# A change to a kernel

A Trainium2 kernel in Tile. Each change is traced through the code before it is run; then its result is given, and at the end why.

## The inputs

From the reference program:

~~~python
D_MODEL = 1024
BATCH = 1
SEQ = 1024
DEPTH = 1
D_MIX = D_MODEL
ATTN_WIDTH = D_MIX // 2
HEAD_DIM = 64
N_HEADS = ATTN_WIDTH // HEAD_DIM
CONV_WIDTH = D_MIX - ATTN_WIDTH
CONV_GROUPS = CONV_WIDTH // HEAD_DIM
CONV_K = 31
D_IN = 3 * ATTN_WIDTH + N_HEADS + 2 * CONV_WIDTH
D_FF = int(math.ceil((8 * D_MODEL / 3) / 256) * 256)
Q_BLOCK = 128
N_MOD = 6
EPS = 1e-6
kernel_name = "fox_conformer_hymba_adaln_trunk"
_drawn_inputs = setup_inputs
def setup_inputs(seed: int = 0) -> dict:
    key = jax.random.key(seed)
    ks = jax.random.split(key, 24)
    f32 = jnp.float32
    L, D = DEPTH, D_MODEL
    def nrm(k, shape, s):
        return jax.random.normal(k, shape, f32) * s
    x = jax.random.normal(ks[0], (BATCH, SEQ, D), f32)
    c = jax.random.normal(ks[1], (BATCH, D), f32)
    w_in = jnp.concatenate([
        nrm(ks[2], (L, D, 3 * ATTN_WIDTH), D ** -0.5),
        nrm(ks[3], (L, D, N_HEADS), 0.5 * D ** -0.5),
        nrm(ks[4], (L, D, 2 * CONV_WIDTH), D ** -0.5),
    ], axis=-1)
    b_f = 2.5 + 0.5 * jax.random.normal(ks[5], (L, N_HEADS), f32)
    conv_w = nrm(ks[6], (L, CONV_K, CONV_WIDTH), CONV_K ** -0.5)
    conv_b = nrm(ks[7], (L, CONV_WIDTH), 0.01)
    conv_ln_g = 1.0 + nrm(ks[8], (L, CONV_WIDTH), 0.05)
    conv_ln_b = nrm(ks[9], (L, CONV_WIDTH), 0.01)
    w_o = nrm(ks[10], (L, D_MIX, D), D_MIX ** -0.5)
    w_ffn_in = nrm(ks[11], (L, D, 2 * D_FF), D ** -0.5)
    w_ffn_out = nrm(ks[12], (L, D_FF, D), D_FF ** -0.5)
    mix_pre_g = 1.0 + nrm(ks[13], (L, D), 0.05)
    mix_post_g = 1.0 + nrm(ks[14], (L, D), 0.05)
    ffn_pre_g = 1.0 + nrm(ks[15], (L, D), 0.05)
    ffn_post_g = 1.0 + nrm(ks[16], (L, D), 0.05)
    ada_w = nrm(ks[17], (L, D, N_MOD * D), 0.5 * D ** -0.5)
    ada_b = nrm(ks[18], (L, N_MOD * D), 0.01)
    return {"x": x, "c": c, "w_in": w_in, "b_f": b_f, "conv_w": conv_w, "conv_b": conv_b,
            "conv_ln_g": conv_ln_g, "conv_ln_b": conv_ln_b, "w_o": w_o,
            "w_ffn_in": w_ffn_in, "w_ffn_out": w_ffn_out,
            "mix_pre_g": mix_pre_g, "mix_post_g": mix_post_g,
            "ffn_pre_g": ffn_pre_g, "ffn_post_g": ffn_post_g,
            "ada_w": ada_w, "ada_b": ada_b}
def setup_inputs(seed=0):
    import zlib
    import numpy as np
    out = dict(_drawn_inputs(seed))
    spreads = {}
    factors = {'conv_b': 8.0,
     'conv_ln_g': 3.939,
     'conv_ln_b': 34.732,
     'mix_pre_g': 3.01,
     'mix_post_g': 3.767,
     'ffn_pre_g': 2.845,
     'ffn_post_g': 4.234,
     'ada_b': 3.682}
    for name, (base, spread) in spreads.items():
        noise = np.random.default_rng([zlib.crc32(name.encode()), seed]).standard_normal(out[name].shape)
        drawn = base * np.exp(spread * noise) if base else spread * noise
        out[name] = __import__('jax').numpy.asarray(drawn.astype(out[name].dtype))
    for name, factor in factors.items():
        out[name] = (out[name] * factor).astype(out[name].dtype)
    return out
~~~

## The kernel

This version passes the check below. Parts that the changes do not touch are left out, as marked.

~~~python
from contextlib import ExitStack
import concourse.bass as bass
import concourse.tile as tile
from concourse import mybir
from concourse.masks import make_identity
from concourse._compat import with_exitstack
F32 = mybir.dt.float32
F32R = mybir.dt.float32r
BF16 = mybir.dt.bfloat16
AF = mybir.ActivationFunctionType
ALU = mybir.AluOpType
PSUM = bass.MemoryType.PSUM
DRAM = bass.MemoryType.DRAM
P = 128
S = 1024
D = 1024
NK = D // P
NT = S // P
# ... lines 19 to 39 left out
):
# ... lines 41 to 48 left out
    def pool(name, bufs=1, side=None, space=None):
# ... lines 50 to 65 left out
    wst = ctx.enter_context(tc.tile_pool(name="wst", bufs=2))
# ... lines 67 to 115 left out
    def rows(r0, n, src):
        d = vrows[r0 : r0 + n, :] if r0 < C_FP else vrows2[r0 - C_FP : r0 - C_FP + n, :]
        (nc.gpsimd if 0 else nc.scalar).dma_start(d, src[0].rearrange("(r q) -> r q", q=P))
# ... lines 119 to 145 left out
    xhat = stp.tile([P, NT, D], F32, name="xhat", bufs=1)
    ss = cst.tile([P, NT], F32, name="ss")
    rstd = cst.tile([P, NT], F32, name="rstd")
    def rstd_of(dst, src, n):
        nc.gpsimd.tensor_scalar(dst, src, 1.0 / n, EPS, ALU.mult, ALU.add)
# ... lines 151 to 158 left out
    def x_scale(t):
        xt = xts.pop(t)
        if str(t) in '124':
# ... lines 162 to 172 left out
    def ada_sc(dst, src, m, j, pre0):
        nc.vector.scalar_tensor_tensor(
            dst, src, ab1[:, m * 8 + j : m * 8 + j + 1], vT[:, pre0 + j : pre0 + j + 1], ALU.add, ALU.mult)
    def ada_sh(dst, src, m, j):
        nc.vector.tensor_tensor(dst, src, vT[:, C_AB + m * 8 + j : C_AB + m * 8 + j + 1], ALU.add)
# ... lines 178 to 196 left out
    def ada_turn(j):
        acc, na = aacc.pop(j)
        w, npe = aw.pop(j), int('40100000'[j])
# ... lines 200 to 207 left out
    def ada_cols(pl, accs, engs):
# ... lines 209 to 217 left out
        for i in range(2 * NK):
            load(i + LP2)
            acc, wi = accs[i], w.pop(i)
            if engs[i] == "D":
                ada_acc(wi, acc)
            else:
# ... lines 224 to 230 left out
                while n > 1:
# ... lines 232 to 259 left out
    WT = 4 * 264
    def split(raw, hi, lo, eng):
        nc.scalar.copy(hi, raw)
        eng.tensor_tensor(lo, raw, hi.bitcast(F32), ALU.subtract)
    def wload(src, a, n, eng, pl=None):
        if pl is None:
            raw = wst.tile([P, WT], F32, tag="raw", name="raw", bufs=2)
            hi = wst.tile([P, WT], F32R, tag="whi", name="whi", bufs=2)
            lo = wst.tile([P, WT], F32R, tag="wlo", name="wlo", bufs=2)
        else:
            raw, hi, lo = [
                pl.tile([P, a * n], dt, name=nm) for nm, dt in (("raw1", F32), ("whi1", F32R), ("wlo1", F32R))]
        nc.sync.dma_start(raw[:, : a * n].rearrange("p (a n) -> p a n", n=n), src)
        split(raw[:, : a * n], hi[:, : a * n], lo[:, : a * n], eng)
        v = lambda t: t[:, : a * n].rearrange("p (a n) -> p a n", n=n)
        return v(hi), v(lo)
    def mm3(ps, sh, sl, mh, ml, first, last):
        nc.tensor.matmul(ps, sh, mh, start=first, stop=False)
        nc.tensor.matmul(ps, sh, ml, start=False, stop=False)
        nc.tensor.matmul(ps, sl, mh, start=False, stop=last)
    def rcopy(dst, src):
        nc.sync.dma_start(dst.bitcast(F32) if dst.dtype == F32R else dst,
                          src.bitcast(F32) if src.dtype == F32R else src)
# ... lines 283 to 290 left out
    def pump(n):
        for _ in range(min(n, len(pool_work))):
            pool_work.pop(0)()
# ... lines 294 to 297 left out
    def proj(col0, use, nxt=None):
        ahead(col0, lambda: wcol(col0))
        w = ready.pop(col0)
# ... lines 301 to 309 left out
    def tick(us):
        due[0] += us
        while due[0] >= 1.36:
# ... lines 313 to 353 left out
    def conv_pair(cb, u):
# ... lines 355 to 357 left out
        N, M = S // 2, CK // 2
        pa, pb = [psI.tile([P, 512], F32, tag="cs", name="csum", bufs=2) for _ in range(2)]
        sm = cvp.tile([P, N + M - 1], F32, tag="csm", name="csm", bufs=1)
# ... lines 361 to 370 left out
        later(v.tensor_tensor, sm, at(1, N + M - 1), at(2, N + M - 1), ALU.add)
# ... lines 372 to 374 left out
        for i in range(M):
            later(v.scalar_tensor_tensor, pb, sm[:, i : i + N - 1], cwn[:, cb, i : i + 1], pb, ALU.mult, ALU.add)
        later(v.scalar_tensor_tensor, acc[:, 1 : S - 1 : 2], sm[:, M : M + N - 1], w(CK - 1), pb, ALU.mult, ALU.subtract)
# ... lines 378 to 395 left out
    def g_load(i):
        col0 = (CG0, CV0)[i]
        graw[i] = wst.tile([P, WT], F32, tag="raw", name="raw", bufs=2)
        nc.sync.dma_start(graw[i][:, :D].rearrange("p (a n) -> p a n", n=P), w_in_v[:, :, col0 : col0 + P])
    def g_split(i):
        raw = graw.pop(i)
        hi = wst.tile([P, WT], F32R, tag="whi", name="whi", bufs=2)
        lo = wst.tile([P, WT], F32R, tag="wlo", name="wlo", bufs=2)
        split(raw[:, :D], hi[:, :D], lo[:, :D], nc.gpsimd if str(i) in '8' else nc.vector)
# ... lines 405 to 412 left out
    def h_scale(a, h):
        h32 = h32s[a, h] = stp.tile([P, 512], F32, tag="h32", name="h32", bufs=3)
        nc.scalar.activation(
            h32, tps.pop((a, h)), AF.Identity, bias=bcol[:, 0, a : a + 1], scale=acol[:, 0, a : a + 1])
    def h_split(a, h):
        split(h32s.pop((a, h)), hTh[:, a, HF[h]], hTl[:, a, HF[h]], nc.gpsimd)
# ... lines 419 to 444 left out
    def vw(g, z):
        n = 256 + (0 if g else NH)
        def f():
            if z == 0:
                raw = wst.tile([P, WT], F32, tag="raw", name="raw", bufs=2)
                hi = wst.tile([P, WT], F32R, tag="whi", name="whi", bufs=2)
                lo = wst.tile([P, WT], F32R, tag="wlo", name="wlo", bufs=2)
            else:
                raw, hi, lo = [vxp.tile([P, 4 * n], dt, name=f"{nm}{g}")
                               for nm, dt in (("vraw", F32), ("vhi", F32R), ("vlo", F32R))]
            v = lambda t: t[:, : 4 * n].rearrange("p (a n) -> p a n", n=n)
            nc.sync.dma_start(v(raw)[:, :, :256], w_in_v[:, 4 * z : 4 * z + 4, V0 + g * 256 : V0 + (g + 1) * 256])
            if g == 0:
                nc.sync.dma_start(v(raw)[:, :, 256:], w_in_v[:, 4 * z : 4 * z + 4, F0 : F0 + NH])
            split(raw[:, : 4 * n], hi[:, : 4 * n], lo[:, : 4 * n], WENG)
# ... lines 460 to 468 left out
    vv = vp.tile([P, NT, NH, 2, HD], F32R, name="vv")
# ... lines 470 to 478 left out
    ff = lsp.tile([P, NT, NH], F32, name="ff")
    zrow = lsp.tile([NH, 512], F32, name="zrow")
    nc.vector.memset(zrow, 0.0)
    def fgate():
        lt = lsp.tile([P, NT * NH], F32, name="lt")
        le = lsp.tile([P, NT * NH], F32, name="le")
        lu = lsp.tile([P, NT * NH], F32, name="lu")
        lw = lsp.tile([P, NT * NH], F32, name="lw")
# ... lines 487 to 508 left out
    for g in range(2):
# ... lines 510 to 514 left out
        ws = [ready.pop(("v", g, z)) for z in range(2)]
        for t in range(NT):
# ... lines 517 to 523 left out
            for a in range(NK):
                wh, wl = ws[a // 4]
# ... lines 526 to 551 left out
    def kq(pr, after=lambda: None):
# ... lines 553 to 623 left out
    def ada_step2():
        n = ASCH.pop(0)
# ... lines 626 to 643 left out
    def norm_step():
        for _ in range(LS):
            if nt[0] < NT:
                normed.append(conv_norm(nt[0]))
                nt[0] += 1
        while len(normed) > (LS if nt[0] < NT else 0):
            conv_silu(*normed.pop(0))
# ... lines 651 to 659 left out
    def nck0_tile():
        nck0.append(wst.tile([P, WT], F32, tag="raw", name="raw", bufs=2)[:, :S])
# ... lines 662 to 666 left out
    while normed or nt[0] < NT:
# ... lines 668 to 799 left out
    def w_o_work():
        tags = "raw,whi,wlo".split(",")
        raws = []
        def load(i):
            if i < NK:
                n, c = divmod(i, NK // 2)
                raws.append(wst.tile([P, WT], F32, tag=tags[i % len(tags)], name="raw", bufs=2)[:, :D].rearrange("p (a n) -> p a n", n=512))
# ... lines 807 to 846 left out
    def pv_step():
        if len(pend) >= LP or (pend and g is None):
            p = pend.pop(0)
# ... lines 850 to 858 left out
    while True:
        g = None
        if s >= 0:
            g = next(gs, None)
        if g is not None:
            g.transposes()
            g.high()
        if PO:
            pv_step()
        run = []
        want = lead + s * rate
        while nsc < want:
            c = next(sc, None)
            if c is None:
                nsc = 10 ** 9
                break
            nsc += 1
            c[0]()
            run.append(c)
        if 0 and g is not None:
            g.low()
        for f in defer:
            f()
        defer = []
        for c in run:
            c[1]()
        if not 0 and g is not None:
            g.low()
        for c in run:
            if c[2] is not None:
                c[2]()
                defer.append(c[3])
        if not PO:
            pv_step()
        if s >= W0 and (s - W0) % WS == 0 and nw < 17:
            next(wo, None)
            nw += 1
        if s > 0 and g is None and not pend:
            break
        if g is not None:
            pend.append(g)
        s += 1
    for f in defer:
        f()
    ms_es.close()
    atp_es.close()
    qkB_es.close()
    qkA_es.close()
    vp_es.close()
    psA_es.close()
    psB, psB_es = pool("psB", 1, space=PSUM)
    g2p, g2p_es = pool("g2p", 1)
    g2b = g2p.tile([P, D], F32, name="g2b")
    h2p, h2p_es = pool("h2p", 1)
    bop = {}
    def b_tiles(pl, ids):
        for i in ids:
            bop[i] = [pl.tile([P, 4, 512], F32R, name=f"b{i}{z}") for z in "hl"]
    b_tiles(h2p, (2, 4))
    bfp, bfp_es = pool("bfp", 1)
    bf = [[bfp.tile([P, 4, 512], F32, name=f"bf{k}{h}") for h in range(2)] for k in range(2)]
    b1 = bfp.tile([P, 4, 512], F32, name="b1")
    (b11, b12), (b21, b22) = bf
    def b_split(i, src):
        for a in range(4):
            split(src[:, a], bop[i][0][:, a], bop[i][1][:, a], nc.vector)
    def h2_t(xt, t):
        hh, cs = t // 4, slice(t % 4 * P, (t % 4 + 1) * P)
        for z in range(2):
            pt = tbank("ptr")
            for c in range(4):
                a = 4 * z + c
                nc.tensor.transpose(pt[:, c * P : (c + 1) * P], xt[:, a * P : (a + 1) * P], ident)
            for c in range(4):
                a = 4 * z + c
                dst, src = bf[z][hh][:, c, cs], pt[:, c * P : (c + 1) * P]
                sc, sh = acol[:, 1, a : a + 1], bcol[:, 1, a : a + 1]
                if t >= 7 and c % 2:
                    nc.vector.tensor_scalar(dst, src, sc, sh, ALU.mult, ALU.add)
                else:
                    nc.scalar.activation(dst, src, AF.Identity, bias=sh, scale=sc)
    def h2_sums(t):
        cs = slice(t % 4 * P, (t % 4 + 1) * P)
# ... lines 942 to 948 stand in the diff
    def fw_load(f):
        raws = []
        for c0 in (f * P, DFF + f * P):
            raw = wst.tile([P, WT], F32, tag="raw", name="raw", bufs=2)
            nc.sync.dma_start(raw[:, :D].rearrange("p (a n) -> p a n", n=P), w1_v[:, :, c0 : c0 + P])
            raws.append(raw)
        g, u = raws
        return {"11": g[:, :512], "12": g[:, 512:1024], "21": u[:, :512], "22": u[:, 512:1024]}
    AOPS = {1: ("11", ALU.add, "22"), 2: ("21", ALU.add, "22"), 3: ("11",), 4: ("22",),
            5: ("11", ALU.add, "12"), 6: ("21", ALU.subtract, "11"), 7: ("12", ALU.subtract, "22")}
    GROUPS = ((2, 4), (5, 1), (7, 3), (6,))
    fwp = {}
    def fw_tile(kind, ids):
        return fwp["l" if ids[0] == 2 else "r"].tile([P, 512 * len(ids)], F32R, name=f"fw{kind}{ids[0]}")
    def fw_operands(blk, ids):
# ... lines 964 to 970 stand in the diff
            if len(o) == 3:
                d = sm[:, z * 512 : (z + 1) * 512]
                nc.gpsimd.tensor_tensor(d, blk[o[0]], blk[o[2]], o[1])
                srcs.append(d)
            else:
                srcs.append(blk[o[0]])
        if len(ids) == 2 and all(len(AOPS[i]) == 3 for i in ids):
            split(sm, hi, lo, nc.vector)
        else:
            for z in range(len(ids)):
                zs = slice(z * 512, (z + 1) * 512)
                split(srcs[z], hi[:, zs], lo[:, zs], nc.vector)
        return {i: (hi[:, z * 512 : (z + 1) * 512], lo[:, z * 512 : (z + 1) * 512]) for z, i in enumerate(ids)}
    def fw_all(f):
        blk = fw_load(f)
        ws = {}
        for ids in GROUPS[1 if f < NE else 0 :]:
# ... lines 988 to 996 stand in the diff
        for z in (1, 0):
            zs = slice(z * 512, (z + 1) * 512)
            if z == 0:
                nc.gpsimd.tensor_tensor(u[:, zs], u[:, zs], u[:, 512:], ALU.add)
            split(u[:, zs], hi[:, zs], lo[:, zs], nc.vector)
        return {i: (hi[:, zs], lo[:, zs]) for i, zs in ((2, slice(0, 512)), (4, slice(512, 1024)))}
    def product(i, w):
        pt = psB.tile([P, 512], F32, tag="mm", name="mm", bufs=6)
        for a in range(4):
# ... lines 1006 to 1012 stand in the diff
    ss3 = cst.tile([P, 2], F32, name="ss3")
    def h2_tile(t, xt):
        h2_t(xt, t)
        if t == 3:
            with tc.high_priority(offset=-100):
                b_split(2, b11)
                for a in range(4):
                    nc.gpsimd.tensor_tensor(b1[:, a], b21[:, a], b11[:, a], ALU.subtract)
                b_split(4, b1)
        elif t > 3:
            h2_sums(t)
    def mix_load(t):
        ts_ = slice(t * P, (t + 1) * P)
        raw = wst.tile([P, WT], F32, tag="raw", name="raw", bufs=2)
        hi = wst.tile([P, WT], F32R, tag="whi", name="whi", bufs=2)
        lo = wst.tile([P, WT], F32R, tag="wlo", name="wlo", bufs=2)
        v = lambda t: t[:, :D].rearrange("p (a n) -> p a n", n=P)
        ml = wst.tile([P, WT], F32, tag="raw", name="raw", bufs=2)[:, :512].rearrange("p (a n) -> p a n", n=P)
        nc.sync.dma_start(ml, mixA_v[1, :, :, ts_])
        nc.sync.dma_start(v(raw)[:, :4], mixA_v[0, :, :, ts_])
        nc.sync.dma_start(v(raw)[:, 4:], mixC_v[:, :, ts_])
        (nc.vector if t in [int(z) for z in "0"] else nc.gpsimd).tensor_tensor(v(raw)[:, :4], v(raw)[:, :4], ml, ALU.add)
        split(raw[:, :D], hi[:, :D], lo[:, :D], WENG)
        return v(hi), v(lo)
    ew = []
# ... lines 1038 to 1049 stand in the diff
        pys = [psB.tile([P, 512], F32, tag="mm", name="py", bufs=6) for n in range(2)]
        for n in range(2):
            py = pys[n]
            for a in range(NK):
                if t == 0 and n == 1:
                    next(wo, None)
                mm3(py, mh[:, a], ml[:, a], woh[:, a, HF[n]], wol[:, a, HF[n]], a == 0, a == NK - 1)
            nc.scalar.activation(yt[:, HF[n]], py, AF.Square, accum_out=ss2[:, t, n : n + 1])
        nc.vector.tensor_tensor(ss2[:, t, 2:3], ss2[:, t, 0:1], ss2[:, t, 1:2], ALU.add)
        rstd_of(ss2[:, t, 3:4], ss2[:, t, 2:3], D)
        for n in range(2):
            nc.vector.scalar_tensor_tensor(
                yt[:, HF[n]], pys[n], ss2[:, t, 3:4], g1b[:, HF[n]], ALU.mult, ALU.mult)
        nc.vector.tensor_tensor(yt, yt, xt, ALU.add)
        nc.sync.dma_start(x1_d[t * P : (t + 1) * P, :], yt)
        nc.scalar.activation(xt, yt, AF.Square, accum_out=ss[:, t : t + 1])
# ... lines 1066 to 1083 stand in the diff
    ws = {}
# ... lines 1085 to 1098 stand in the diff
    def sums24(f, m, m4):
        m2, u0, p = [fwe.tile([P, 512], F32, tag=g, name=g, bufs=2) for g in ("m2", "u0", "p")]
        nc.scalar.copy(m2, m)
        tt(u0, m4, m2, add)
        if f < NE:
            nc.scalar.copy(p, m4)
# ... lines 1105 to 1118 stand in the diff
        ft(g)
    def out_operands(k):
        d, w = [wst.tile([P, WT], F32, tag="raw", name="raw", bufs=2) for _ in range(2)]
        hi = wst.tile([P, WT], F32R, tag="whi", name="whi", bufs=2)
        lo = wst.tile([P, WT], F32R, tag="wlo", name="wlo", bufs=2)
        nc.sync.dma_start(d[:, :512], act_d[k, :, HF[0]])
        for z in range(2):
            nc.sync.dma_start(w[:, z * 512 : (z + 1) * 512], w2_v[:, z * (NF // 2) + k, HF[1]])
        nc.gpsimd.tensor_tensor(d[:, 512:1024], w[:, :512], w[:, 512:1024], sub)
        split(d[:, :1024], hi[:, :1024], lo[:, :1024], nc.vector)
        return hi, lo
    for f in range(NF):
        cur = ws
        if f < NE:
            m2, u0, p, m4 = firsts[f]
        else:
            m = product(2, cur[2])
            m2, u0, p, m4 = sums24(f, m, product(4, cur[4]))
        m5, y = ft("m5"), ft("y")
        g0, g1, u1 = ft("g0"), ft("g1"), ft("u1", 2)
        if f + 1 < NF:
            ws = fw_all(f + 1)
        if f + 1 == NF:
            pre = [out_operands(k) for k in range(2)]
        m = product(5, cur[5])
        nc.scalar.copy(m5, m)
        tt(p, m4, m5, sub)
        m = product(1, cur[1])
        tt(g0, m, p, add)
        tt(y, m, m2, sub)
        m = product(7, cur[7])
        tt(g0, m, g0, add)
        m = product(3, cur[3])
        tt(g1, m, m5, add)
        tt(y, m, y, add)
        m = product(6, cur[6])
        tt(u1, m, y, add)
        for h, (g, u) in enumerate(((g0, u0), (g1, u1))):
            nc.scalar.activation(g, g, AF.Silu)
            (nc.vector if f == NF - 1 else nc.gpsimd).tensor_tensor(u, u, g, ALU.mult)
            ([nc.gpsimd, nc.scalar, nc.sync][0] if f >= NF - 1 else nc.sync).dma_start(act_d[f, :, HF[h]], u)
        if f >= 4:
            next(row2, None)
    for _ in row2:
        pass
    fw_es.close()
    fwe_es.close()
    h2r_es.close()
    fwr_es.close()
    h2q_es.close()
    h2p_es.close()
    psB_es.close()
    psT_es.close()
    NH2 = NF // 2
    psC, psC_es = pool("psC", 1, space=PSUM)
    op, op_es = pool("op", 1)
    ob, ob_es = pool("ob", 1, side="right")
    blocks = {}
    otiles = {}
    for b in ("a22", "b22"):
        for k in reversed(range(NH2)):
            otiles[b, k] = ob.tile([P, 512], F32, name=f"{b}{k}")
    def a_load(b, k):
        r, z = int(b[0]) - 1, int(b[1]) - 1
        if b == "22":
            t = otiles["a22", k]
        else:
            t = op.tile([P, 512], F32, tag=f"a11{k}" if b == "11" else f"ax{k}", name="ablk", bufs=1)
        nc.sync.dma_start(t, act_d[z * NH2 + k, :, HF[r]])
        blocks["a" + b, k] = t
    def w2_load(b, k):
        z, n = int(b[0]) - 1, int(b[1]) - 1
        if b == "22":
            t = otiles["b22", k]
        elif b == "11":
            t = op.tile([P, 512], F32, tag=f"b11{k}", name="bblk", bufs=1)
        else:
            t = op.tile([P, 512], F32, tag="bs", name="bblk", bufs=4)
        nc.sync.dma_start(t, w2_v[:, z * NH2 + k, HF[n]])
        blocks["b" + b, k] = t
    PRODS = (
        (3, ("11",), ("12", sub, "22"), ("a11", "b12", "b22")),
        (1, ("11", add, "22"), ("11", add, "22"), ("a22", "b11")),
        (4, ("22",), ("21", sub, "11"), ("b21",)),
        (7, ("12", sub, "22"), ("21", add, "22"), ("a12", "b21")),
        (5, ("11", add, "12"), ("22",), ("b12",)),
# ... lines 1205 to 1213 left out
    def operand_sums(pr, k):
        _, ao, bo, _ = pr
        sm = None
        if len(ao) == 3 or len(bo) == 3:
            if pr[0] == 6 and k >= NH2 - 4:
                sm = op.tile([P, 512], F32, tag="bs", name="sm6", bufs=4)
            else:
                sm = wst.tile([P, WT], F32, tag="raw", name="raw", bufs=2)
        srcs = []
        for z, (o, c) in enumerate(((ao, "a"), (bo, "b"))):
            zs = slice(z * 512, (z + 1) * 512)
            if len(o) == 3:
                eng = nc.vector if c == "b" and len(ao) == 3 else nc.gpsimd
                eng.tensor_tensor(sm[:, zs], blocks[c + o[0], k], blocks[c + o[2], k], o[1])
                srcs.append(sm[:, zs])
            else:
                srcs.append(blocks[c + o[0], k])
        return sm, srcs
    def operand_split(pr, sums, hi, lo):
        sm, srcs = sums
        if len(pr[1]) == 3 and len(pr[2]) == 3:
            split(sm[:, :1024], hi[:, :1024], lo[:, :1024], nc.vector)
# ... lines 1236 to 1239 left out
    def w2_sum(k):
        t = op.tile([P, 512], F32, name=f"bsum{k}", bufs=1)
        tt(t, blocks["b11", k], blocks["b12", k], add)
# ... lines 1243 to 1252 left out
    def sumsq(t, n, src):
        jk = op.tile([P, 512], BF16, tag="jk4", name="jk4", bufs=2)
        nc.scalar.activation(jk, src, AF.Square, accum_out=ss2[:, t, n : n + 1])
# ... lines 1256 to 1322 left out
    def prep_split(j):
# ... lines 1324 to 1333 left out
        else:
            hi = wst.tile([P, WT], F32R, tag="whi", name="whi", bufs=2)
            lo = wst.tile([P, WT], F32R, tag="wlo", name="wlo", bufs=2)
        if pr[0] == 6 and k >= NH2 - KL:
            late.append((k, hi, lo))
        operand_split(pr, sums.pop(j), hi, lo)
# ... lines 1340 to 1349 left out
    ops.update(enumerate(pre))
# ... lines 1351 to 1354 left out
    for j, (pr, k) in enumerate(seq):
# ... lines 1356 to 1363 left out
        if k >= 1:
            for _ in range(-(-len(pend) // max(1, NH2 - 2 - k))):
                pend.pop(0)[1]()
        hi, lo = ops.pop(j)
# ... lines 1368 to 1381 left out
    for t in range(3):
# ... lines 1383 to 1387 left out
        e = nc.gpsimd if str(t) in "012" else nc.vector
# ... lines 1389 to 1413 left out
    for c0, w, src in ((0, 512, C[21, 3]), (512, 256, y2[3][:, :256]), (768, 256, y2[3][:, 256:])):
        nc.vector.scalar_tensor_tensor(src, src, rs[:, 3:4], x1s[3][:, c0 : c0 + w], ALU.mult, ALU.add)
        nc.sync.dma_start(outd[7 * P :, c0 : c0 + w], src)
# ... lines 1417 to 1445 left out
~~~

## The check

Each version is built for the chip and then run in the instruction-level simulator with its race detector on. The run must end, and the outputs must be finite and agree with the reference within bounds. A version can fail by a data race, a semaphore race, a deadlock, NaN or inf, wrong values, a read of memory that it has not written, or a refusal by the build. The simulator fills memory that was never written with NaN and refuses most reads of bytes that still belong to an earlier tile. Tile gives a tile its slot at its first write; tiles of one tag take their slots in the order in which the code first writes them, while other ready work may be reordered; a deadlock over slots is found when the kernel is built.

## Change 1, to the kernel above

~~~diff
--- before.py
+++ after.py
@@ -942,7 +942,6 @@
         e = nc.vector if str(t) in "67" else nc.gpsimd
         e.tensor_tensor(b1[:, :, cs], b11[:, :, cs], b22[:, :, cs], ALU.add)
         e.tensor_tensor(b21[:, :, cs], b21[:, :, cs], b22[:, :, cs], ALU.add)
-        e = nc.vector if str(t) in "6" else nc.gpsimd
         e.tensor_tensor(b11[:, :, cs], b11[:, :, cs], b12[:, :, cs], ALU.add)
         e.tensor_tensor(b12[:, :, cs], b12[:, :, cs], b22[:, :, cs], ALU.subtract)
     yp, yp_es = pool("yp", 2)
@@ -964,7 +963,7 @@
         hi, lo = fw_tile("h", ids), fw_tile("l", ids)
         sm = None
         if any(len(AOPS[i]) == 3 for i in ids):
-            sm = fwp["s"].tile([P, 1024], F32, tag="sm", name="sm", bufs=fwp["n"])
+            sm = fwp["s"].tile([P, 1024], F32, tag=fwp["t"], name="sm", bufs=fwp["n"])
         srcs = []
         for z, i in enumerate(ids):
             o = AOPS[i]
@@ -988,9 +987,9 @@
             ws.update(fw_operands(blk, ids))
         return ws
     fw0, fw0_es = pool("fw0", 1)
-    fwp.update(s=fw0, n=1)
+    fwp.update(s=yp, n=2, t="yt")
     def early(f):
-        u = fw0.tile([P, 1024], F32, tag="sm", name="u_e", bufs=1)
+        u = wst.tile([P, WT], F32, tag="raw", name="raw", bufs=2)[:, :1024]
         hi, lo = [fw0.tile([P, 1024], F32R, name=f"e{z}{f}") for z in "hl"]
         nc.sync.dma_start(
             u.rearrange("p (a n) -> p a n", n=P), w1_v[:, :, DFF + f * P : DFF + (f + 1) * P])
@@ -1006,7 +1005,7 @@
             cs = slice(a * P, (a + 1) * P)
             mm3(pt, w[0][:, cs], w[1][:, cs], bop[i][0][:, a], bop[i][1][:, a], a == 0, a == 3)
         return pt
-    NE = 2
+    NE = 3
     first = []
     mixA_v = mixA.rearrange("z (a p) s -> z p a s", p=P)
     ss2 = cst.tile([P, NT, 4], F32, name="ss2")
@@ -1038,12 +1037,12 @@
     mx = {}
     done = []
     for t in range(NT):
+        mh, ml = mx.pop(t) if t in mx else mix_load(t)
+        if 1 and t + 1 < NT:
+            mx[t + 1] = mix_load(t + 1)
         if t == 6:
             with tc.high_priority(offset=-100):
                 ew.extend(early(f) for f in range(NE))
-        mh, ml = mx.pop(t) if t in mx else mix_load(t)
-        if 1 and t + 1 < NT:
-            mx[t + 1] = mix_load(t + 1)
         xt = yp.tile([P, D], F32, tag="xt2", name="xt2", bufs=4)
         nc.sync.dma_start(xt, xd[t * P : (t + 1) * P, :])
         yt = yp.tile([P, D], F32, tag="yt", name="yt", bufs=2)
@@ -1066,18 +1065,18 @@
         rstd_of(rstd[:, t : t + 1], ss[:, t : t + 1], D)
         (nc.vector if t == 7 else nc.gpsimd).tensor_scalar(xt, yt, rstd[:, t : t + 1], 0.0, ALU.mult, ALU.add)
         done.append((t, xt))
-        if len(done) > 1:
+        while len(done) > (2 if t < NT - 2 else 1):
             h2_tile(*done.pop(0))
     wop_es.close()
     h2q, h2q_es = pool("h2q", 1, side="right")
-    b_tiles(h2q, (7, 1, 5))
+    b_tiles(h2q, (1, 5))
     fwr, fwr_es = pool("fwr", 1, side="right")
     fwp["r"] = fwr
     for f in range(NE):
         ps = []
         for i in (2, 4):
             ps.append(product(i, ew[f][i]))
-            if (f, i) == ((0, 2), (0, 4), (1, 2), (1, 4))[2]:
+            if (f, i) == (NE - 1, 2):
                 h2_tile(*done.pop(0))
         first.append(ps)
     blk = fw_load(0)
@@ -1085,14 +1084,13 @@
     with tc.high_priority(offset=-60):
         for ids in GROUPS[1:3]:
             ws.update(fw_operands(blk, ids))
-    for i, src in ((5, b22), (1, b1), (7, b21)):
-        b_split(i, src)
-        if i == 1:
-            ws.update(fw_operands(blk, GROUPS[3]))
+    b_split(5, b22)
+    b_split(1, b1)
+    ws.update(fw_operands(blk, GROUPS[3]))
     fw0_es.close()
     yp_es.close()
     h2r, h2r_es = pool("h2r", 1, side="right")
-    b_tiles(h2r, (6, 3))
+    b_tiles(h2r, (6, 3, 7))
     fwe, fwe_es = pool("fwe", 1, side="right")
     add, sub = ALU.add, ALU.subtract
     tt = nc.vector.tensor_tensor
@@ -1105,14 +1103,14 @@
             m4 = p
         return m2, u0, p, m4
     firsts = [sums24(f, *first[f]) for f in range(NE)]
-    for i, src in ((3, b12), (6, b11)):
+    for i, src in ((7, b21), (3, b12), (6, b11)):
         b_split(i, src)
     bfp_es.close()
     fw, fw_es = pool("fw", 1)
     def ft(name, bufs=1):
         return fw.tile([P, 512], F32, tag=name, name=name, bufs=bufs)
     row2 = ada_row(fw, 5, ffn_post_g, g2b, 128, tbank)
-    fwp.update(l=fw, s=fw, n=2)
+    fwp.update(l=fw, s=fw, n=2, t="sm")
     for _ in range(2):
         fw.tile([P, 1024], F32, tag="sm", name="sm", bufs=2)
     for g in ("g0", "g1", "y"):
~~~

### Trace

1. The diff in order.
 - `h2_sums`: one `e =` line goes, so the last two sums at t=7 move from gpsimd to vector.
 - `fw_operands`: the `sm` tag comes from `fwp["t"]`.
 - `fwp.update(s=yp, n=2, t="yt")`: early `sm` tiles share `yp` tag "yt". `early` takes `u` from `wst` tag "raw".
 - `NE` goes from 2 to 3.
 - The mix loads move ahead of `early` at t=6.
 - `done` is drained later: two stay pending for t<6, one from t=6.
 - `b_tiles(h2q, (1, 5))` and `b_tiles(h2r, (6, 3, 7))`: operand 7 moves to `h2r`. The insertion point of `h2_tile(7)` becomes `(NE - 1, 2)`.
 - The split order becomes 5, 1, operands of group 6, then 7, 3, 6. The later `fwp.update` sets t="sm".

2. `h2_sums`. At t=7, `e` is vector for all four sums. All operands are F32 tiles in `bfp`, in SBUF and of equal shape, so they are legal on vector. The order b1, b21, b11, b12 is kept: b1 reads b11 before `b11 += b12`, and b11 reads b12 before `b12 -= b22`. The values are unchanged.

3. `sm` in "yt". The slot is [P,1024] F32 (4096 B), the size of `yt`, and both users pass bufs=2. Writers in code order are yt(6), yt(7), sm(5,1), sm(7,3), sm(6). sm(5,1) waits for yt(6), whose last readers are the x1 store, the Square and the tensor_scalar. sm(6) waits for the split of sm(5,1), which writes `fwr` tiles not used before. `yp_es.close()` follows the `GROUPS[3]` call, so no `sm` is first used after its pool closes. Later calls use s=fw, t="sm", which matches `fw.tile(... tag="sm" ... bufs=2)`.

4. `u` in "raw". `[:, :1024]` of 1056 columns gives 1024 = 8*128 for the rearrange, and `u[:, 512:]` is 512:1024. The DMA fills all 1024 before any read. The z=1 half is split first, and z=0 then adds `u[:, 512:]`, which is still intact. The values match the earlier form.

5. Could "raw" with two slots lock? Order near t=6: mix_load(7) takes raw and ml, then u(0), u(1), u(2), then g and u of `fw_load(0)`. raw(7) and ml need both slots at once, and both are released after the add and the split. That split needs a whi/wlo slot, held by mix 5 and mix 6. Mix 5 frees at the t=5 matmuls, coded earlier. Each `u` is freed by splits into its own `fw0` tiles (`e{z}{f}`). g and u of fw_load then follow. No holder waits for a later raw tile.

6. `done` and "xt2" (bufs=4). t=0: [0]; t=1: [0,1]; t=2: [0,1,2] pops 0. So at most three xt are live through t=5, which pops 3. t=6: [4,5,6] pops 4 and 5. t=7: [6,7] pops 6. Tile 7 remains and is popped once, at f=2, i=2. Four slots cover this. `h2_tile(3)`, which makes operands 2 and 4, still precedes `h2_tile(4)`, whose sums overwrite b11 and b1. Bop 2 and 4 have their writers before the first `product(2, ...)`.

7. PSUM. `first` holds 3*2 = 6 "mm" tiles and `bufs=6`, so the count is exactly full. The pys of t=7 release at their two scalar_tensor_tensor reads. `h2_tile(7)` inside the loop takes `tbank("ptr")`, not "mm". The next "mm" tile, the seventh, is `product(5)` of f=0; it needs tile 1, read by sums24(0).

8. `fwe` has bufs=2 for "m2", "u0" and "p", but `firsts` now makes three sets. Does the third set block everything? m2(f2) needs m2(f0), last read by `tt(y, m, m2, sub)` after product 1 of f=0. p(f2) needs p(f0), last read in the first g0 line. u0(f2) needs u0(f0), last read by the act_d store after Silu of g0.
 Meanwhile mm tiles 5 and 6 (f=2) stay held. For f=0, products 5, 1, 7, 3 are tiles 7, 8, 9, 10 and need tiles 1 to 4, freed by sums24(0) and (1), which fit in two slots. Product 6 is tile 11 and at worst needs tile 5, hence u0(f2), hence u0(f0).

9. Does u0(f0) depend on product 6? g0 is fed by products 1 and 7 and by p = m4 - m5. Silu(g0), `u0*g0` and the h=0 store read nothing from u1 or product 6. They are coded later but are ready, and stand on different tags. So the chain is at worst: product 7, g0, Silu, mult, store, u0(f2), tile 5, product 6. It has no cycle.
 It does need the scheduler to pass a waiting write over. The loop already relies on that: `ws = fw_all(f + 1)` writes the single-buffered `fwr` tiles before the code that reads the current ones in `product(5, cur[5])`. Those reads must be placed ahead of the blocked writes.

10. Do other holders join that chain? Product 7 needs bop[7], split from b21 into `h2r`, which waits for freed `wop`/`fw0`/`yp` space: the w_o matmuls, the first products, the operand sums and h2_tile(7). y, g0 and m5 live in `fw`, which waits for `bfp`, whose last readers in the code are splits 7, 3, 6. Those splits write `h2r` and need none of `fwe`. fw_all(1) may hold both raw slots and both "sm" slots until f=0's operands are read, but f=0's operands are complete before it. The chain stays open.

11. bop[7] and b21. The final b21 is written by h2_sums(7) and read only by split 7, before `bfp_es.close()`. `b_split(5, b22)` and `b_split(1, b1)` read tiles finished in h2_tile(7). Group 6 needs only blk and `sm`.

12. f=NE. `fw_all(f)` with f=0..2 skips group (2,4), and ew supplies 2 and 4. fw_all(3), called at f=2, builds (2,4) from fwp["l"]=fw, set by then. At f=3 sums24 leaves `p` for `tt(p, m4, m5, sub)`, which writes it before any read. The tuple from sums24 is consistent for f<NE.

13. Space in KiB. wst 24.75, g2p 4, h2p 32, bfp 40, yp 24 of visible tags, and fw0 24 (was 20).
 - In the t loop, with w_o hi/lo at 64 as the split weights imply: 212.75, was 208.75.
 - After wop closes: h2q 32, fwr 20, total 200.75, was 212.75.
 - After yp and fw0 close: 24.75+4+32+40+32+20+48+12 = 212.75, unchanged.
 So the loop rises to a level that the passing version already reached, unless wop holds further tiles. The lines opening wop and placing `g1b` are left out, so the absolute total cannot be formed.

14. Weighing. No race, value or unwritten-read fault was found. The riskiest new access is the third write of "u0" into two slots with all six "mm" banks held. It is closed by u0(f0)'s chain, which ends at the h=0 store without product 6. The remaining risks are the unseen contents of wop in the space sum and the scheduler's handling of that chain. The forecast is a pass.

Verdict before the run: it passes the check (chance of passing: 79 in 100).

### Result

The version passed the check. It also gave the right result on a Trainium2 chip.

## Why change 1 passed

A near version read memory that it had not written, or went out of bounds:

~~~text
RuntimeError: Attempt to read data for sbuf tensor bf11_4972 (id: 660) accessed memory that's potentially conflicting with
  - q2_5_3822 (line 543, id: 494)
~~~

From that version to this one:

~~~diff
--- before.py
+++ after.py
@@ -1066,5 +1066,5 @@
         (nc.vector if t == 7 else nc.gpsimd).tensor_scalar(xt, yt, rstd[:, t : t + 1], 0.0, ALU.mult, ALU.add)
         done.append((t, xt))
-        if len(done) > (2 if t < NT - 2 else 1):
+        while len(done) > (2 if t < NT - 2 else 1):
             h2_tile(*done.pop(0))
     wop_es.close()
~~~

The easiest place to break was the queue `done`. The printed code drains it only in the t loop and by one `h2_tile(*done.pop(0))` at `(f, i) == (NE - 1, 2)`, so exactly one tile may remain after the loop.

With `while len(done) > (2 if t < NT - 2 else 1)`, t=5 leaves [4, 5]. At t=6 the bound falls to 1 and tiles 4 and 5 are popped. At t=7 tile 6 goes and [7] remains for the single late pop.

The near version's `if` pops only one tile per trip. After t=6 it holds [5, 6], and after t=7 [6, 7]. The late pop takes tile 6, and `h2_tile(7)` never runs. Columns 384:512 of `bf[0][1]` and `bf[1][1]` are then never written.

`(b11, b12), (b21, b22) = bf` makes b22 the tile named `bf11`. The message names `bf11_4972` as read over bytes of the earlier tile `q2_5_3822`. The reader is likely `b_split(5, b22)`, the first printed code to read all four 128-column parts of b22.

The deciding rule, that most reads of bytes which still belong to an earlier tile are refused, stands under the check and shows in the message; the count comes from the code.

The trace in hindsight. The forecast was right. Step 6 decided it: "t=6: [4,5,6] pops 4 and 5" and one tile left is exactly what the near version lacks.

Step 8 is false in "needs tile 5, hence u0(f2)". Tile 5 is `product(2, ...)` of f=2, and its only reader is `nc.scalar.copy(m2, m)`. It needs m2(f2), hence m2(f0), last read by `tt(y, m, m2, sub)`. Step 9 repeats this in "store, u0(f2), tile 5, product 6". u0(f2) and the copy into p(f2) free tile 6. They wait on the last reads of m2(f0), p(f0) and u0(f0), the latest in the code being the h=0 store of f=0, and none of these needs product 6, so the conclusion stands.

The pass settles the build's slot order and the space fit. Step 13 rested on left-out `wop` lines, and step 9 partly on how the scheduler passes over waiting writes.

To carry over. When a change deepens a software queue and lowers its bound part-way through the loop, list the queue for the last trips and check that the items left equal the pops coded after the loop.
